# A change to a kernel

A Trainium2 kernel in Tile. Each change is traced through the code before it is run; then its result is given, and at the end why.

## The inputs

From the reference program:

~~~python
D_MODEL = 1024
BATCH = 1
SEQ = 1024
DEPTH = 1
MLA_HEADS = 4
MLA_NOPE = 128
MLA_ROPE = 64
MLA_V = 128
Q_LORA = D_MODEL // 4
KV_LORA = D_MODEL // 8
MLA_QK = MLA_NOPE + MLA_ROPE
MLA_WIDTH = MLA_HEADS * MLA_V
DIFF_HEADS = 4
DIFF_D = 64
DIFF_V = 2 * DIFF_D
DIFF_QK_WIDTH = DIFF_HEADS * 2 * DIFF_D
DIFF_WIDTH = DIFF_HEADS * DIFF_V
MIX_WIDTH = MLA_WIDTH + DIFF_WIDTH
IN_WIDTH = Q_LORA + KV_LORA + MLA_ROPE + 2 * DIFF_QK_WIDTH + DIFF_WIDTH
SPLITS = (Q_LORA, Q_LORA + KV_LORA, Q_LORA + KV_LORA + MLA_ROPE,
          Q_LORA + KV_LORA + MLA_ROPE + DIFF_QK_WIDTH,
          Q_LORA + KV_LORA + MLA_ROPE + 2 * DIFF_QK_WIDTH)
D_FF = 4 * D_MODEL
N_BUCKETS = 32
MAX_DISTANCE = 128
ROPE_THETA = 10000.0
EPS = 1e-6
Q_BLOCK = 128
HEAD_DIM = 64
MIX_WIDTH_2 = D_MODEL
POOL_WIDTH = MIX_WIDTH_2 // 4
POOL_GROUPS = 4
POOL_GROUP_DIM = POOL_WIDTH // POOL_GROUPS
POOL_WINDOWS = (2, 4, 8, 16)
FOX_WIDTH = MIX_WIDTH_2 // 2
FOX_HEADS = FOX_WIDTH // HEAD_DIM
def setup_inputs(seed=0):
    out = dict(first_inputs(seed))
    for name, value in second_inputs(seed + 1).items():
        if name != "x":
            out[name + "_2"] = value
    return out
def setup_inputs(seed=0):
    import zlib
    import numpy as np
    out = dict(_drawn_inputs(seed))
    spreads = {}
    factors = {'q_a_norm_w': 8.0,
     'kv_a_norm_w': 8.0,
     'mla_q_norm_w': 8.0,
     'mla_k_norm_w': 8.0,
     'diff_q_norm_w': 4.678,
     'diff_k_norm_w': 4.641,
     'lambda_k2': 2.771,
     'diff_out_norm_w': 5.084,
     'mlp_norm_w': 3.349,
     'mem_2': 2.961,
     'norm_g_2': 8.0,
     'pool_scale_2': 8.0,
     'fox_q_g_2': 8.0,
     'fox_k_g_2': 8.0,
     'mem_norm_g_2': 8.0,
     'w_mem_kv_2': 2.992,
     'mem_q_g_2': 8.0,
     'mem_k_g_2': 8.0}
    for name, (base, spread) in spreads.items():
        noise = np.random.default_rng([zlib.crc32(name.encode()), seed]).standard_normal(out[name].shape)
        drawn = base * np.exp(spread * noise) if base else spread * noise
        out[name] = __import__('jax').numpy.asarray(drawn.astype(out[name].dtype))
    for name, factor in factors.items():
        out[name] = (out[name] * factor).astype(out[name].dtype)
    return out
~~~

## The kernel

This version passes the check below. Parts that the changes do not touch are left out, as marked.

~~~python
import math
from contextlib import ExitStack
import concourse.bass as bass
import concourse.tile as tile
from concourse import mybir
from concourse.bass import ts
from concourse.masks import make_identity
from concourse._compat import with_exitstack
F32 = mybir.dt.float32
FR = mybir.dt.float32r
BF16 = mybir.dt.bfloat16
AF = mybir.ActivationFunctionType
ALU = mybir.AluOpType
AX = mybir.AxisListType
PSUM = bass.MemoryType.PSUM
DRAM = bass.MemoryType.DRAM
P = 128
S = 1024
D = 1024
NT = S // P
KT = D // P
EPS = 1e-6
DB = 1
LAM_INIT = 0.8 - 0.6 * math.exp(0.0)
TW = 1920
PK_ATTN, PK_QA, PK_KVA = 0, 8, 10
PK_MQN, PK_MQR, PK_MKN, PK_MKR = 11, 12, 13, 14
PK_DQ, PK_DK, PK_DO = 15, 16, 17
PK_MLP, PK_NG2, PK_MEMN = 18, 26, 34
PK_POOL = 42
PK_FQ, PK_FK, PK_EQ, PK_EK, PK_FQX = 44, 45, 46, 47, 48
PK_BF, PK_LAM = 49, 57
PK_N = 57 + 256
def bc(ap, axis, n):
    v = ap.unsqueeze(axis)
    shape = list(v.shape)
    shape[axis] = n
    return v.broadcast_to(shape)
@with_exitstack
def two_block_kernel(ctx: ExitStack, tc: tile.TileContext, a: dict, out: bass.AP):
# ... lines 41 to 43 left out
    class Pool_:
        def __init__(self, name, side=None, space=None):
            self.stack = ExitStack()
            kw = {} if space is None else {"space": space}
            self.pool = self.stack.enter_context(tc.tile_pool(name=name, bufs=1, side=side, reuse_waits="tile", **kw))
        def __call__(self, tag, shape, dtype=F32, bufs=1):
            return self.pool.tile([P, *shape] if shape[0] != -1 else list(shape[1:]), dtype, tag=tag, name=tag, bufs=bufs)
        def close(self):
            self.stack.close()
    class PsPools:
        def __init__(self, name, *tags):
            self.pools = [(t, Pool_(f"{name}{i}", space=PSUM)) for i, t in enumerate(tags)]
            self.rest = Pool_(f"{name}r", space=PSUM)
        def __call__(self, tag, *args, **kw):
            return next((p for t, p in self.pools if tag in t), self.rest)(tag, *args, **kw)
        def close(self):
            self.rest.close()
            for _, p in reversed(self.pools):
                p.close()
# ... lines 63 to 65 left out
    dr = ctx.enter_context(tc.tile_pool(name="dr", bufs=1, space=DRAM))
    def hi(dst, src, scale=1.0):
        act.activation(dst, src, AF.Copy, scale=scale)
    def lo(dst, src, h, scale=None):
        hf = h.bitcast(F32)
        if scale is None:
            dve.tensor_tensor(out=dst, in0=src, in1=hf, op=ALU.subtract)
        else:
            dve.scalar_tensor_tensor(out=dst, in0=src, scalar=scale, in1=hf, op0=ALU.mult, op1=ALU.subtract)
    def plo(dst, src, h):
        pool.tensor_tensor(out=dst, in0=src, in1=h.bitcast(F32), op=ALU.subtract)
    def mm3(ps, lh, ll, rh, rl, first, last, more=False):
        kw = {"skip_group_check": True} if more else {}
        pe.matmul(ps, lh, rh, start=first, stop=False, **kw)
        pe.matmul(ps, lh, rl, start=False, stop=False, **kw)
        pe.matmul(ps, ll, rh, start=False, stop=last, **kw)
    def rsqrt(sm, name, dst, v, n, mul=None, const=1.0):
        ln, y0, t = (sm(f"{name}_{x}", [n], bufs=2) for x in ("ln", "y0", "t"))
        act.activation(ln, v, AF.Ln)
        act.activation(y0, ln, AF.Exp, scale=-0.5)
        dve.tensor_tensor(out=t, in0=v, in1=y0, op=ALU.mult)
        dve.tensor_tensor(out=t, in0=t, in1=y0, op=ALU.mult)
        dve.tensor_scalar(out=t, in0=t, scalar1=-0.5 * const, scalar2=1.5 * const, op0=ALU.mult, op1=ALU.add)
        if mul is None:
            dve.tensor_tensor(out=dst, in0=t, in1=y0, op=ALU.mult)
        else:
            dve.scalar_tensor_tensor(out=dst, in0=y0, scalar=mul, in1=t, op0=ALU.mult, op1=ALU.mult)
    def scal(out_, in_, s1, op0, s2=None, op1=None):
        kw = {} if op1 is None else {"op1": op1}
        dve.tensor_scalar(out=out_, in0=in_, scalar1=s1, scalar2=s2, op0=op0, **kw)
    MUL, ADD, SUB = ALU.mult, ALU.add, ALU.subtract
# ... lines 97 to 102 left out
    do_g = cp("do_g", [1])
    def col(i, n=1, p0=0, p1=P):
        return pk[p0:p1, i : i + n]
    mh_scr = dr.tile([8, P, S], F32, name="mh_scr")
    ml_scr = dr.tile([8, P, S], F32, name="ml_scr")
    mrq_scr = dr.tile([2, 2, 2 * P, S], F32, name="mrq_scr")
    mrk_scr = dr.tile([2, 2 * P, S], F32, name="mrk_scr")
    dq_scr = dr.tile([2, 4, 2 * P, S], F32, name="dq_scr")
    dk_scr = dr.tile([4, 2 * P, S], F32, name="dk_scr")
    v_scr = dr.tile([8, 2, S, P], F32, name="v_scr")
    t_scr = dr.tile([4, 2048], F32, name="t_scr")
    k_scr = dr.tile([4, P * 2049], F32, name="k_scr")
    fq_scr = dr.tile([4, 2 * P, S], F32, name="fq_scr")
    fl_scr = dr.tile([4, P, S], F32, name="fl_scr")
    fk_scr = dr.tile([4, 2 * P, S], F32, name="fk_scr")
    fv_scr = dr.tile([8, S, P], F32, name="fv_scr")
    eq_scr = dr.tile([2, 2 * P, S], F32, name="eq_scr")
    xT_scr = dr.tile([2, 32, S], F32, name="xT_scr")
    x_scr = dr.tile([S, D], F32, name="x_scr")
    x1_scr = dr.tile([S, D], F32, name="x1_scr")
    a_scr = {(n, g): dr.tile([4, P, 512], F32, name=f"a_{n}_{g}") for n in ("L11", "L12", "L22", "S1", "S2", "S3", "S4") for g in range(4)}
    def put2(scr, z, t, us):
        z = z.bitcast(F32)
        if us is None:
            sync.dma_start(scr[:, :, ts(t, P)].rearrange("b p t -> p b t"), z)
            return
        v = scr.rearrange("b (p u) s -> u p b s", u=2)
        for u in us:
            sync.dma_start(v[u][:, :, ts(t, P)], z)
# ... lines 132 to 139 left out
    def load_raw(rp, w_ap, parts, kts=range(KT), bufs=8):
        rs = []
        for kt in kts:
            r = rp("wr", [512], bufs=bufs)
            n = 0
            for c0, m in parts:
                sync.dma_start(r[:, n : n + m], w_ap[kt * P : (kt + 1) * P, c0 : c0 + m])
                n += m
            rs.append((kt, r[:, :n]))
        return rs
    def split_w(wp, rs, gain, bufs=8):
        ws = []
        for kt, r in rs:
            n = r.shape[1]
            h = wp("wh", [512], FR, bufs=bufs)
            l = wp("wl", [512], FR, bufs=bufs)
            hi(h[:, :n], r, gain(kt))
            lo(l[:, :n], r, h[:, :n], gain(kt))
            ws.append((h, l))
        return ws
    def load_w(wp, w_ap, parts, gain, bufs=10, rbufs=3):
        return sum((split_w(wp, load_raw(wp, w_ap, parts, (kt,), rbufs), gain, bufs) for kt in range(KT)), [])
    def to_T(pst, src, th, tl, t, n=KT):
        for j in range(n):
            pe.transpose(pst[:, ts(j, P)], src[:, ts(j, P)], ident)
        pv = pst[:, : n * P].rearrange("p (j t) -> p j t", t=P)
        hi(th[:, :, ts(t, P)], pv)
        lo(tl[:, :, ts(t, P)], pv, th[:, :, ts(t, P)])
    def proj(pst, ws, aTh, aTl, t, n):
        for k, (h, l) in enumerate(ws):
            mm3(pst[:, :n], aTh[:, k, ts(t, P)], aTl[:, k, ts(t, P)], h[:, :n], l[:, :n], k == 0, k == len(ws) - 1)
        return pst
# ... lines 172 to 182 left out
    def rope(x4, t, tmp1, tmp2, h, eng=dve):
        eng.tensor_tensor(out=tmp1, in0=x4, in1=bc(cos[:, t, :], 1, h), op=MUL)
        eng.tensor_tensor(out=tmp2[:, :, 0:32], in0=x4[:, :, 32:64], in1=bc(sin[:, t, 0:32], 1, h), op=MUL)
        eng.tensor_tensor(out=tmp2[:, :, 32:64], in0=x4[:, :, 0:32], in1=bc(sin[:, t, 32:64], 1, h), op=MUL)
        eng.tensor_tensor(out=x4, in0=tmp1, in1=tmp2, op=ADD)
# ... lines 188 to 213 left out
    def load_x(t):
        xts.append(a0("xt", [KT, P], bufs=3))
        for j in (slice(0, KT),) if t else (slice(0, KT // 2), slice(KT // 2, KT)):
            sync.dma_start(xts[t][:, j], a["xT"][j.start * P : j.stop * P, ts(t, P)].rearrange("(k p) t -> p k t", p=P))
            if t == 0:
                split_x(t, j)
                for kt in range(j.start, j.stop):
                    wc.extend(split_w(wp, load_raw(ap_, w_in, ((0, 448),), (kt,)), g_attn))
    def split_x(t, j=slice(0, KT)):
        hi(xTh[:, j, ts(t, P)], xts[t][:, j])
        (lo if t < 2 else plo)(xTl[:, j, ts(t, P)], xts[t][:, j], xTh[:, j, ts(t, P)])
# ... lines 225 to 256 left out
    def load_up(name, w_ap, kt, c0, n, g):
        r = ap_("wr", [512], bufs=8)
        h = am(f"{name}h", [n], FR)
        l = am(f"{name}l", [n], FR)
        sync.dma_start(r[:, :n], w_ap[ts(kt, P), c0 : c0 + n])
        hi(h, r[:, :n], g)
        lo(l, r[:, :n], h, g)
        return h, l
# ... lines 265 to 326 left out
    def load_oh(ab, j):
        ohs.append(ab("oh", [-1, 32, 512], bufs=2))
        sync.dma_start(ohs[-1], a["c_onehot"][:, ts(j, 512)])
    def bias_row(ab, j):
        oh = ohs.pop(0)
        if j < 2:
            load_oh(ab, j + 2)
        pst = ps("bias", [512])
        pe.matmul(pst[:4, :], relb, oh, start=True, stop=True)
        br = oh[:4, :]
        act.activation(br, pst[:4, :], AF.Copy)
        act.dma_start(t_scr[:, ts(j, 512)], br)
# ... lines 339 to 420 left out
    def load_v(vs, scr):
        for u, v in enumerate(vs):
            pool.dma_start(v, scr[u].rearrange("(t p) d -> p t d", p=P))
    def pT(p, pth, ptl, j, n=NT):
        for b0 in range(0, n, 4):
            m = min(4, n - b0)
            pt = ps("pt", [512], bufs=2)
            for b in range(m):
                pe.transpose(pt[:, ts(b, P)], p[:, ts(b0 + b, P)], ident)
            pv = pt[:, : m * P].rearrange("p (b q) -> p b q", q=P)
            hi(pth[:, b0 : b0 + m, ts(j, P)], pv)
            lo(ptl[:, b0 : b0 + m, ts(j, P)], pv, pth[:, b0 : b0 + m, ts(j, P)])
    def av(kp, vh, vl, pth, ptl):
        po = ps("av", [512])
        for k in range(NT):
            mm3(po[:, :256], vh[:, k, :], vl[:, k, :], pth[:, k, :], ptl[:, k, :], k == 0, k == NT - 1)
        ot = kp("ot", [256])
        act.activation(ot, po[:, :256], AF.Copy)
        return ot
    def back(ot):
        pt = ps("bt", [512])
        for j in range(2):
            pe.transpose(pt[:, ts(j, P)], ot[:, ts(j, P)], ident)
        return pt
    class MLA:
        def __init__(self, h):
            self.h, self.q = h, [None, None]
        def prep(self):
            h = self.h
            self.k = [pml("K", [S], FR, bufs=6) for _ in range(3)]
            for z, src in zip(self.k, (mh_scr, ml_scr)):
                pool.dma_start(z, src[4 + h])
            pool.dma_start(self.k[2], mrk_scr[h // 2, ts(h % 2, P), :])
            self.v = [pml("V", [NT, P], FR, bufs=4) for _ in range(2)]
            load_v(self.v, v_scr[h])
        def prep_q(self, c):
            h = self.h
            self.q[c] = q = [pml("Q", [512], FR, bufs=8) for _ in range(4)]
            for z, src in zip(q, (mh_scr, ml_scr)):
                pool.dma_start(z, src[h, :, ts(c, 512)])
            for u in range(2):
                pool.dma_start(q[2 + u], mrq_scr[u, h // 2, ts(h % 2, P), ts(c, 512)])
# ... lines 463 to 484 left out
            def values():
                ot.append(av(pmx, *v, *pt))
            def finish():
                po = back(ot[0])
                dve.reciprocal(rs, rs)
                for i in range(2):
                    scal(o_t[t - 1 + i][:, ts(h, P)], po[:, ts(i, P)], rs[:, i : i + 1], MUL)
            return (lambda: pT(p, *pt, j), values, finish) if j else (lambda: pT(p, *pt, j),)
    class Diff:
        def __init__(self, h):
            self.h, self.q = h, [None, None]
        def prep(self):
            h = self.h
            kv = pdf if h % 2 else pde
            self.v = [kv("V", [NT, P], FR, bufs=2) for _ in range(2)]
            self.k = [kv("K", [S], FR, bufs=2) for _ in range(2)]
            for m in range(2):
                pool.dma_start(self.k[m], dk_scr[h, ts(m, P), :])
            load_v(self.v, v_scr[4 + h])
            self.bt = pdf("bt", [TW])
            sync.dma_start(self.bt, k_scr[h][0 : P * 2048].rearrange("(p m) -> p m", m=2048)[:, 127 : 127 + TW])
        def prep_q(self, c):
            self.q[c] = []
            for m in range(2):
                qs = [pdf("Q", [512], FR, bufs=8) for _ in range(2)]
                for u in range(2):
                    pool.dma_start(qs[u], dq_scr[u, self.h, ts(m, P), ts(c, 512)])
                self.q[c].append(qs)
        def scores(self, t):
            h, j = self.h, t % 2
            if j == 0:
                self.pt = (pdf("PTh", [NT, 256], FR), pdf("PTl", [NT, 256], FR))
                self.rs = sm("drs", [2], bufs=3)
            qs = ts(t % 4, P)
            pm = []
            s1 = sm("ds1", [1], bufs=3)
            sums = (self.rs[:, j : j + 1], s1)
            for m in range(2):
                s = ps("sc", [1024], bufs=2)
                for n in range(2):
                    sl = ts(n, 512)
                    qh, ql = self.q[t // 4][m]
                    pe.matmul(s[:, sl], qh[:, qs], self.k[m][:, sl], start=True, stop=False)
                    pe.matmul(s[:, sl], ql[:, qs], self.k[m][:, sl], start=False, stop=True)
                p = pdf(f"P{m}", [S], bufs=2)
                mx = sm(f"dmx{m}", [1], bufs=3)
                b0 = 896 - P * t
                dve.tensor_tensor_reduce(out=p, in0=s, in1=self.bt[:, b0 : b0 + S], scale=-1.0, scalar=3.0e38, op0=ADD, op1=ALU.min, accum_out=mx)
                act.activation(p, p, AF.Exp, bias=mx, scale=-1.0, accum_out=sums[m])
                pm.append(p)
            cc = sm("dcc", [1], bufs=3)
            dve.reciprocal(s1, s1)
            dve.scalar_tensor_tensor(out=cc, in0=sums[0], scalar=lam_n, in1=s1, op0=MUL, op1=MUL)
            if h == 3 and t >= 2:
                dve.scalar_tensor_tensor(out=pm[0], in0=pm[1], scalar=cc, in1=pm[0], op0=MUL, op1=ADD)
            else:
                act.activation(pm[1], pm[1], AF.Copy, scale=cc)
                pool.tensor_tensor(out=pm[0], in0=pm[0], in1=pm[1], op=ADD)
            pt, rs, v = self.pt, self.rs, self.v
            ot = []
            def values():
                ot.append(av(pdf, *v, *pt))
            def finish():
                po = back(ot[0])
                ss = sm("dss", [2], bufs=2)
                for i in range(2):
                    jk = pdf("jk", [P])
                    act.activation(jk, po[:, ts(i, P)], AF.Square, accum_out=ss[:, i : i + 1])
                e = sm("de", [2], bufs=2)
                dve.tensor_tensor(out=e, in0=rs, in1=rs, op=MUL)
                dve.scalar_tensor_tensor(out=e, in0=e, scalar=EPS * P, in1=ss, op0=MUL, op1=ADD)
                r = sm("dr", [2], bufs=2)
                rsqrt(sm, "dr", r, e, 2, const=math.sqrt(P))
                for i in range(2):
                    scal(o_t[t - 1 + i][:, 512 + P * h : 512 + P * (h + 1)], po[:, ts(i, P)], r[:, i : i + 1], MUL)
            return (lambda: pT(pm[0], *pt, j), values, finish) if j else (lambda: pT(pm[0], *pt, j),)
    def interleave(streams, ahead=4):
        plan = {}
        def at(slot, order, f):
            if f is not None:
                plan.setdefault(slot, []).append((order, len(plan.get(slot, [])), f))
        for s0, order, later, heads, *skips in streams:
            skips = skips[0] if skips else ()
            free = [s for s in range(s0, s0 + NT * len(heads) + len(skips)) if s not in skips]
            for k, hd in enumerate(heads):
                slots = free[NT * k : NT * (k + 1)]
                at(slots[0] - ahead, 0, hd.prep)
                pairs = getattr(hd, "pairs", range(NT // 2))
                for c in range(2):
                    at(slots[min(2 * n for n, pr in enumerate(pairs) if pr // 2 == c)] - 1, 1, lambda hd=hd, c=c: hd.prep_q(c))
                for n in range(NT):
                    def scores(hd=hd, t=2 * pairs[n // 2] + n % 2, slot=slots[n], later=later):
                        for (lag, o), f in zip(later, hd.scores(t)):
                            at(slot + lag, o, f)
                    at(slots[n], order, scores)
        slot = min(plan)
        while slot <= max(plan):
            done = set()
            while True:
                todo = [x for x in sorted(plan.get(slot, []), key=lambda x: x[:2]) if x[1] not in done]
                if not todo:
                    break
                done.add(todo[0][1])
                todo[0][2]()
            slot += 1
    B1, B2 = [0, 5.7, 1, 4, 3, 6], [1, 4.5, 2, 4, 3, 3.5]
    lt_ = lambda f: [(f[0], f[1]), (f[2], f[3]), (f[4], f[5])]
    interleave([(0, 5.5, lt_(B1), [MLA(h) for h in range(4)]), (6 - 0, 5.7, lt_(B2), [Diff(h) for h in range(4)], range(12, 12 + 0))], 3)
    sm.close()
    pdf.close()
    pde.close()
    pmx.close()
    pmp.close()
    pml.close()
    ps.close()
    def sub(out_, a_, b_, eng=None):
        (eng or dve).tensor_tensor(out=out_, in0=a_, in1=b_, op=SUB)
    HK = KT // 2
    pr = Pool_("pr", "right")
    ph = Pool_("ph", "right")
    T_ = {"R22": (ph("R22h", [HK, 512], FR), ph("R22l", [HK, 512], FR))}
    r1h, r1l = ph("r1h", [KT, 512], FR), ph("r1l", [KT, 512], FR)
    r1 = lambda k0: (r1h[:, k0 : k0 + HK], r1l[:, k0 : k0 + HK])
    T_["R11"], T_["R21"] = r1(0), r1(HK)
    NG = 16
    w_up, w_down = a["w_up"][0], a["w_down"][0]
    du = Pool_("du", "right")
    phr = Pool_("phr", "right")
    hraw = [phr(f"hraw{i}", [KT, 512]) for i in range(2)]
    t_raw = hraw[0][:, :HK], hraw[1][:, :HK], hraw[1][:, HK:], hraw[0][:, HK:]
    def norm(xn, sm, x1, junk=None):
        ss = sm("nss", [1], bufs=2)
        act.activation(xn if junk is None else junk, x1, AF.Square, accum_out=ss)
        scal(ss, ss, 1.0 / D, MUL, EPS, ADD)
        r = sm("nr", [1], bufs=2)
        rsqrt(sm, "nr", r, ss, 1)
        scal(xn, x1, r, MUL)
        return xn
    def load_w_out(ws, p, rp, w_ap, gain, kts=range(KT), bufs=2, w=D):
        for kt in kts:
            h = p(f"woh{kt}", [D], FR)
            l = p(f"wol{kt}", [D], FR)
            g = gain(kt)
            for n in range(D // w):
                r = rp("wor", [w], bufs=bufs)
                sync.dma_start(r, w_ap[ts(kt, P), ts(n, w)])
                hi(h[:, ts(n, w)], r, 1.0 if g is None else g)
                if g is None and 5 >> kt & 1:
                    plo(l[:, ts(n, w)], r, h[:, ts(n, w)])
                else:
                    lo(l[:, ts(n, w)], r, h[:, ts(n, w)], g)
            ws.append((h, l))
    cw = Pool_("cw")
    wo = []
    c0 = Pool_("c0")
    rp = Pool_("cr")
    load_w_out(wo, cw, rp, a["w_out"][0], lambda k: None if k < 4 else do_g, bufs=3, w=512)
    rp.close()
    cx = Pool_("cx")
    sm = Pool_("csm")
    pu = Pool_("dups", space=PSUM)
    ps = ps_pool("cps", ("hT",))
    ps.rest.close()
    ps_o, ps_l = Pool_("cpo", space=PSUM), Pool_("cpl", space=PSUM)
    oT, xns = [], []
    def turn_o(t):
        if t % 2:
            z = pr("R11", [2, KT, P], FR)
            oT.append((z[:, 0], z[:, 1]))
        else:
            oT.append(tuple(c0(x, [KT, P], FR) for x in ("mTh", "mTl")))
        to_T(ps_o("oT", [1024]), o_t[t], *oT[t], 0)
    def turn_h(t, prio=ExitStack):
        pst = ps("hT", [1024])
        for j in range(KT):
            pe.transpose(pst[:, ts(j, P)], xns[t][:, ts(j, P)], ident)
        with prio():
            _turn_h(t, pst)
    def _turn_h(t, pst):
        half, sl = t // 4, ts(t % 4, P)
        raw = hraw[half][:, :, sl]
        dve.tensor_tensor(out=raw, in0=pst.rearrange("p (j t) -> p j t", t=P), in1=bc(col(PK_MLP, 8), 2, P), op=MUL)
        if half == 0:
            hi(r1h[:, :, sl], raw)
            lo(r1l[:, :, sl], raw, r1h[:, :, sl])
        else:
            h, l = T_["R22"]
            hi(h[:, :, sl], raw[:, HK:])
            t1, t3, t2, t4 = (z[:, :, sl] for z in t_raw)
            sub(t1, t3, t1)
            lo(l[:, :, sl], raw[:, HK:], h[:, :, sl])
            sub(t3, t2, t3)
            sub(t2, t2, t1)
            sub(t4, t4, t2)
    def left(src):
        m = px_n[0]
        z = px(f"x{m % 6 if m < 14 else (m - 12) % NT}", [2, HK, P], FR)
        px_n[0] += 1
        hi(z[:, 0], src)
        lo(z[:, 1], src, z[:, 0])
        return z
    class Up:
        def __init__(self, g):
            self.g = g
            self.L = {}
        def load(self, i):
            g = self.g
            r = (du if i == 1 else du2)(f"ur{i}{g % 2}", [KT, P])
            (sync if g else pool).dma_start(r, w_up[:, ts(2 * g + i - 1, P)].rearrange("(k p) f -> p k f", p=P))
            for j in (1, 2):
                self.L[i, j] = r[:, HK * (j - 1) : HK * j]
        def P(self, n):
            L, g = self.L, self.g
            if n == 5:
                self.S1 = de("S1", [HK, P])
                dve.tensor_tensor(out=self.S1, in0=L[2, 1], in1=L[2, 2], op=ADD)
            elif n == 6:
                self.S2 = de("S2", [HK, P])
                sub(self.S2, self.S1, L[1, 1])
            elif n == 7:
                self.S3 = de("S3", [HK, P])
                sub(self.S3, L[1, 1], L[2, 1])
            elif n == 3:
                self.S4 = de("S4", [HK, P])
                sub(self.S4, L[1, 2], self.S2)
            src = {1: lambda: L[1, 1], 2: lambda: L[1, 2], 3: lambda: self.S4, 4: lambda: L[2, 2], 5: lambda: self.S1,
                   6: lambda: self.S2, 7: lambda: self.S3}[n]()
            z = left(src)
            rh, rl = T_[{1: "R11", 2: "R21", 3: "R22", 4: "T4", 5: "T1", 6: "T2", 7: "T3"}[n]]
            if n == 1:
                self.X = pu("X", [512], bufs=2)
            elif n == 2:
                self.Z = (ps if g > 1 else ps_z)("Z", [512], bufs=2)
            elif n == 5:
                self.Y = ps("Y", [512], bufs=2)
            pst = {1: "X", 6: "X", 7: "X", 4: "X", 5: "Y", 3: "Y", 2: "Z"}[n]
            pst = getattr(self, pst)
            for k in range(HK):
                mm3(pst, z[:, 0, k], z[:, 1, k], rh[:, k], rl[:, k], k == 0 and n in (1, 2, 5), k == HK - 1, n in (3, 4, 6, 7))
            if n == 1:
                self.p1 = de("p1", [512], bufs=2) if g > 1 else first["p1"][:, g]
                act.activation(self.p1, pst, AF.Copy)
            elif n == 2:
                self.a11 = self.out(self.p1, pst, "a11")
            elif n == 5:
                self.p5 = da("p5", [512])
                act.activation(self.p5, pst, AF.Copy)
            elif n == 6:
                self.u2 = da("u2", [512])
                act.activation(self.u2, pst, AF.Copy)
            elif n == 7:
                self.a22 = self.out(self.p5, pst, "a22")
                self.spill(self.a22, "L22")
            elif n == 3:
                a12 = self.out(self.u2, pst, "a12")
                s3 = da("s3", [512])
                sub(s3, self.a11, a12)
                self.spill(s3, "S3")
                dve.tensor_tensor(out=a12, in0=a12, in1=self.a22, op=ADD)
                self.spill(a12, "S1")
                self.s2 = da("s2", [512])
                sub(self.s2, a12, self.a11)
                self.spill(self.s2, "S2")
            elif n == 4:
                a21 = self.out(None, pst, "a21")
                self.spill(a21, "L12")
                s4 = da("s4", [512])
                sub(s4, a21, self.s2)
                self.spill(s4, "S4")
        def out(self, sb, pst, name):
            z = first[name][:, self.g] if name in first and self.g < 2 else da(name, [512], bufs=2)
            if sb is None:
                act.activation(z, pst, AF.Relu)
            else:
                dve.tensor_tensor(out=z, in0=sb, in1=pst, op=ADD)
                act.activation(z, z, AF.Relu)
            act.activation(z, z, AF.Square)
            if name == "a11":
                self.spill(z, "L11")
            return z
        def spill(self, z, name):
            pool.dma_start(a_scr[name, self.g // 4][self.g % 4], z)
    def up(seq):
        for g, n in seq:
            if g not in ups:
                ups[g] = Up(g)
                ups[g].load(1)
                ups[g].load(2)
            ups[g].P(n)
    px_n = [0]
    ups = {0: Up(0), 1: Up(1)}
    for u in ups.values():
        u.load(1)
    turn_o(0)
    for t in range(NT):
        if t + 1 < NT:
            turn_o(t + 1)
        x1 = px(f"x{t}", [D])
        pool.dma_start(x1, x_in[ts(t, P), :])
        mh, ml = oT[t]
        for n in range(2):
            pst = ps_l("lin", [512], bufs=2)
            for k in range(KT):
                mm3(pst, mh[:, k, :], ml[:, k, :], wo[k][0][:, ts(n, 512)], wo[k][1][:, ts(n, 512)], k == 0, k == KT - 1)
                if t and n == 1 and k == 3:
                    turn_h(t - 1)
            dve.tensor_tensor(out=x1[:, ts(n, 512)], in0=pst, in1=x1[:, ts(n, 512)], op=ADD)
        pool.dma_start(x1_scr[ts(t, P), :], x1)
        xn = cx("xn", [D], bufs=1) if t < NT - 1 else c0("mTh", [KT, P]).rearrange("p k t -> p (k t)")
        with tc.high_priority():
            xns.append(norm(xn, sm, x1))
    ps_l.close()
    ps_o.close()
    ps_z = Pool_("dpz", space=PSUM)
    first = {n: px(f"x{i}", [2, 512]) for n, i in (("p1", 6), ("a11", 7))}
    up([(0, 1), (0, 2), (1, 1)])
    turn_h(NT - 1, tc.high_priority)
    up([(1, 2)])
    ps_z.close()
    ps.pools[0][1].close()
    sm.close()
    cx.close()
    c0.close()
    cw.close()
    du2 = Pool_("du2")
    dt = Pool_("dt")
    ps = ps_pool("dps")
    for name in ("T1", "T2", "T3", "T4"):
        T_[name] = dt(f"{name}h", [HK, 512], FR), dt(f"{name}l", [HK, 512], FR)
    def split_h(name, raw, sl):
        h, l = T_[name]
        hi(h[:, :, sl], raw[:, :, sl])
        lo(l[:, :, sl], raw[:, :, sl], h[:, :, sl])
    seven = (1, 2, 5, 6, 7, 3, 4)
    for g in range(2):
        ups[g].load(2)
    for n, i in ((1, 0), (2, 2), (3, 1), (4, 3)):
        for t in range(4):
            split_h(f"T{n}", t_raw[i], ts(t, P))
    phr.close()
    de = Pool_("de")
    da = Pool_("da", "right")
    up([(0, 5), (1, 5)] + [(0, n) for n in seven[3:]] + [(1, n) for n in seven[3:]])
    for g in range(2, NG):
        up([(g, n) for n in seven])
    ps.close()
    da.close()
    de.close()
    dt.close()
    du2.close()
    du.close()
    ph.close()
    phr = Pool_("phw", "right")
    dd = Pool_("dd")
    dd1 = Pool_("dd1")
    acc_p = Pool_("dacc")
    sm = Pool_("dsm")
    ps = ps_pool("dps2")
    r12 = [phr(x, [4, 512]) for x in ("R12", "R22", "T1", "T2")]
    R0 = {(1, 2): r12[0], (2, 2): r12[1], (1, 1): pr("R11", [4, 512]), (2, 1): phr("R21", [4, 512])}
    x1_t = [None] * NT
    g_t = []
    acc = {n: [acc_p(f"acc{n}_{i}", [512]) for i in range(4)] for n in (1, 5, 6)}
    def norm2(t, junk):
        with tc.high_priority():
            norm(x1_t[t], sm, x1_t[t], junk)
    def turn2(t, pst):
        for n in range(2):
            j = slice(4 * n, 4 * n + 4)
            to_T(pst(), x1_t[t][:, ts(n, 512)], h3h[:, j], h3l[:, j], t, 4)
    def spill2(t, n):
        pool.dma_start(x_scr[ts(t, P), ts(n, 512)], x1_t[t][:, ts(n, 512)])
    def pair(tag, src):
        h, l = ((dd1 if tag == "W1" else dd)(f"{tag}{x}", [4, 512], FR) for x in "hl")
        hi(h, src)
        lo(l, src, h)
        return h, l
    names = {1: "L11", 2: "L12", 3: "S4", 4: "L22", 5: "S1", 6: "S2", 7: "S3"}
    x22 = {}
    lastg = 4096 // 1024 - 1
    for g in range(lastg + 1):
        R = {} if g else R0
        for j in (1, 2) if g else ():
            for l in (1, 2):
                R[j, l] = (pr if j == l == 1 else phr)(f"R{j}{l}", [4, 512])
        def load_R(j, l):
            src = w_down[ts(g, 1024), ts(l - 1, 512)].rearrange("(q u p) d -> u p q d", u=2, p=P)
            sync.dma_start(R[j, l], src[j - 1])
        for m, n in enumerate((1, 2, 5, 6, 3, 7, 4)):
            sa = phr("sa", [4, 512], bufs=2)
            if n < 3:
                load_R(n, 1)
            sync.dma_start(sa, a_scr[names[n], g].rearrange("q p t -> p q t"))
            if n == 1:
                w = R[1, 1]
                if g:
                    load_R(1, 2)
            elif n == 2:
                w = R[2, 1]
                load_R(2, 2)
                if g == 0:
                    load_R(1, 2)
                    for t in range(NT):
                        x1_t[t] = px(f"x{t}", [D])
                    for t in range(4):
                        pool.dma_start(x1_t[t][:, 0:512], x1_scr[ts(t, P), 0:512])
                    for t in range(4):
                        pool.dma_start(x1_t[t][:, 512:1024], x1_scr[ts(t, P), 512:1024])
                    for t in range(4, NT):
                        pool.dma_start(x1_t[t][:, 0:512], x1_scr[ts(t, P), 0:512])
            elif n == 5:
                w = t1 = phr("T1", [4, 512]) if g else r12[2]
                sub(t1, R[1, 2], R[1, 1])
            elif n == 6:
                w = t2 = phr("T2", [4, 512]) if g else r12[3]
                sub(t2, R[2, 2], t1)
            elif n == 7:
                w = R[1, 2]
                sub(w, R[2, 2], R[1, 2])
            elif n == 3:
                w = R[2, 2]
            else:
                w = R[2, 1]
                sub(w, t2, R[2, 1])
            with tc.high_priority() if g == 0 and n == 1 else ExitStack():
                wh, wl = pair(f"W{(7 * g + m) % 3}", w)
                ah, al = pair(f"A{(7 * g + m) % 2}", sa)
            for i in range(4):
                pst = ps("dn", [512], bufs=4)
                for q in range(4):
                    mm3(pst, ah[:, q, ts(i, P)], al[:, q, ts(i, P)], wh[:, q], wl[:, q], q == 0, q == 3)
                if n in acc:
                    z = acc[n][i]
                else:
                    z = x1_t[i + 4 * (n in (4, 7))][:, ts(int(n in (3, 7)), 512)]
                if g == 0 and n in (1, 5, 6, 7):
                    act.activation(z, pst, AF.Copy)
                    continue
                dve.tensor_tensor(out=z, in0=z, in1=pst, op=SUB if n == 4 else ADD)
                if g < lastg:
                    continue
                x1i, x2i = x1_t[i], x1_t[4 + i]
                c11, c12, c21, c22 = x1i[:, 0:512], x1i[:, 512:1024], x2i[:, 0:512], x2i[:, 512:1024]
                def add(z, y):
                    dve.tensor_tensor(out=z, in0=z, in1=y, op=ADD)
                if n == 1:
                    add(c11, z)
                    add(acc[6][i], z)
                    x22[i] = acc_p(f"acc1_{i}", [512])
                    sync.dma_start(x22[i], x1_scr[ts(4 + i, P), 512:1024])
                elif n == 2:
                    spill2(i, 0)
                elif n == 5:
                    add(c12, z)
                    add(z, x22[i])
                elif n == 6:
                    add(c12, z)
                    add(c22, z)
                elif n == 3:
                    spill2(i, 1)
                    norm2(i, ps("jk", [D]))
                elif n == 7:
                    add(c21, z)
                    add(c22, acc[5][i])
                    spill2(4 + i, 1)
                elif n == 4:
                    if i == 0:
                        phr.close()
                        pr.close()
                        ph = Pool_("ph3", "right")
                        h3h, h3l = ph("hTh", [KT, S], FR), ph("hTl", [KT, S], FR)
                    spill2(4 + i, 0)
                    norm2(4 + i, ps("jk", [D]))
                    turn2(i, lambda: pu("X", [512], bufs=2))
                    g_t.append(px(f"x{i}", [D]))
    ps.close()
    pu.close()
    sm.close()
    acc_p.close()
    dd1.close()
    dd.close()
    py = Pool_("py")
    ctx.callback(py.close)
    aTh = py("aTh", [2, S], FR)
    aTl = py("aTl", [2, S], FR)
    ekh, ekl = py("ekh", [4, 256], FR), py("ekl", [4, 256], FR)
    ev = [py(f"ev{t}", [4, 2, 64], FR) for t in range(2)]
    tri, ones = g_t[0][:, 768:896], g_t[0][:, 896:1024]
    ii = g_t[1][:, 768:832]
    identb, cmask = g_t[1][:, 832:896].bitcast(BF16), g_t[1][:, 896:960].bitcast(BF16)
    pool.dma_start(ii, a["c_ii"])
    w2 = a["w_in_2"][0]
    g2 = lambda k: col(PK_NG2 + k)
    wp = Pool_("ewp", "right")
    WR = 5
    parts = [(w2, ((512, 512),)), (w2, ((1024, 512),)), (w2, ((2048, 8), (2568, 256))), (a["w_mem_kv_2"][0], ((0, 512),)),
             (w2, ((0, 512),)), (w2, ((2056, 512),)), (w2, ((1536, 512),)), (w2, ((2824, 256),))]
    raws = []
    def load_part():
        if len(raws) < len(parts):
            raws.append(load_raw(wp, *parts[len(raws)], bufs=WR))
    def part_w(i, gain=g2):
        return split_w(wp, raws[i], gain, 9)
    load_part()
    gp_ = Pool_("egp", "right")
    sm = Pool_("esm", "right")
    ps = ps_pool("eps", ("qkT", "cum", "cuT"))
    def lin():
        return ps("lin", [512], bufs=4 + 0)
    def h64(ap):
        return ap.rearrange("p (h d) -> p h d", d=64)
    ep = Pool_("ep1")
    mem0 = [[gp_(x, [512], FR, bufs=2) for _ in range(2)] for x in ("ge", "gy")]
    cm_f = ep("cm", [P])
    pool.dma_start(cm_f, a["c_cmask"])
    pool.dma_start(tri, a["c_tri"])
    pool.memset(ones, 1.0)
    pool.tensor_copy(identb, ident)
    pool.tensor_copy(cmask, cm_f)
    def head_norm(ep, pst, c0, nh, tag, r0=None):
        n = nh * 64
        sq = ep("hsq", [512 if nh > 4 else 256])
        act.activation(sq[:, :n], pst[:, c0 : c0 + n], AF.Square)
        ss = sm(f"{tag}ss", [nh], bufs=2)
        dve.tensor_reduce(out=ss, in_=h64(sq[:, :n]), axis=AX.X, op=ADD)
        if r0 is not None:
            scal(ss, ss, r0, MUL, r0, MUL)
        scal(ss, ss, 1.0 / 64, MUL, EPS, ADD)
        r = sm(f"{tag}r", [nh], bufs=2)
        rsqrt(sm, f"{tag}r", r, ss, nh, mul=r0)
        return r
    def spill_T(ep, st, n, gain, scrs, t):
        pt = ps("qkT", [512], bufs=2)
        for j in range(n):
            pe.transpose(pt[:, ts(j, P)], st[:, ts(j, P)], ident)
        th, tl = ep("sTh", [512], FR, bufs=2), ep("sTl", [512], FR, bufs=2)
        w = n * P
        hi(th[:, :w], pt[:, :w], gain)
        lo(tl[:, :w], pt[:, :w], th[:, :w], gain)
        for z, dsts in zip((th, tl), scrs):
            z = z[:, :w].rearrange("p (h t) -> p h t", t=P)
            for scr, us in dsts:
                put2(scr, z, t, us)
    memT, rms = [], []
    def load_mem(t):
        hs, ls = [], []
        for n in range(2):
            r = wp("wr", [512], bufs=WR)
            sync.dma_start(r.rearrange("p (k t) -> p k t", t=P), a["memT"][512 * n : 512 * (n + 1), ts(t, P)].rearrange("(k p) t -> p k t", p=P))
            h = ep(f"memTh{n}", [512], FR) if t else mem0[0][n]
# ... lines 1035 to 1071 left out
    for t in range(NT):
# ... lines 1073 to 1077 left out
        L = sm("fL", [8], bufs=2)
# ... lines 1079 to 1129 left out
    def silu(ep, dst, pst, n):
        d = ep("ge", [512], bufs=2)[:, :n]
        y = ep("gy", [512], bufs=2)[:, :n]
        act.activation(d, pst, AF.Exp, scale=-1.0)
        scal(d, d, 1.0, ADD, 3.0e38, ALU.min)
        act.activation(y, d, AF.Ln)
        act.activation(y, y, AF.Exp, scale=-1.0)
        dve.tensor_tensor(out=d, in0=d, in1=y, op=MUL)
        dve.scalar_tensor_tensor(out=d, in0=d, scalar=-2.0, in1=y, op0=ADD, op1=MUL)
        dve.scalar_tensor_tensor(out=dst, in0=d, scalar=-1.0, in1=pst, op0=MUL, op1=MUL)
    ep = Pool_("ep2")
    ws = part_w(4)
    PAD = 16
# ... lines 1143 to 1159 left out
        def shadd(dst, src, w, p0=0):
            dve.tensor_tensor(out=dst[p0:P, PAD:], in0=src[p0:P, PAD:], in1=src[p0:P, PAD - w : PAD - w + S], op=ADD)
# ... lines 1162 to 1175 left out
    def pool_map(i, dh, dl):
        for n in range(2):
            sl = ts(n, 512)
            pst = lin()
            mm3(pst, wplh[:, i, :], wpll[:, i, :], dh[:, sl], dl[:, sl], True, True)
            dve.tensor_tensor(out=gt[:, i, sl], in0=gt[:, i, sl], in1=pst, op=MUL)
        hi(aTh[:, i, :], gt[:, i, :])
        lo(aTl[:, i, :], gt[:, i, :], aTh[:, i, :])
    kt_ = {}
    class Fox:
        def __init__(self, h):
            self.h, self.q, self.k1 = h, [None, None], None
            self.x = "xy"[h % 2]
            self.pairs = [int(c) for c in {"x": "2310", "y": "0231"}[self.x]]
        def prep_k(self):
            h, x = self.h, self.x
            kq = kx if x == "x" else kt_["y"]
            self.k1 = kq(f"K1{x}", [S], FR, bufs=2)
            self.k2 = kq(f"K2{x}", [S], FR, bufs=2)
            pool.dma_start(self.k1, fk_scr[h // 2, ts(h % 2, P), :])
            pool.dma_start(self.k2[0:64, :], fk_scr[h // 2].rearrange("(p u) s -> u p s", u=2)[0, ts(h % 2, 64), :])
            pool.dma_start(self.k2[64:68, :], xT_scr[1, 4 * h : 4 * h + 4, :])
        def prep(self):
            h, x = self.h, self.x
            if self.k1 is None:
                self.prep_k()
            if self.q[self.pairs[0] // 2] is None:
                self.prep_q(self.pairs[0] // 2)
            self.vv = kt_[x](f"V{x}", [NT, P], FR, bufs=2)
            pool.dma_start(self.vv, fv_scr[h].rearrange("(t p) d -> p t d", p=P))
        def prep_q(self, c):
            h, x = self.h, self.x
            if self.q[c] is not None:
                return
            kq = kx if x == "x" else kt_["y"]
            q1 = kq(f"Q1{x}", [512], FR, bufs=2)
            q2 = kq(f"Q2{x}", [512], FR, bufs=2)
            self.q[c] = (q1, q2)
            pool.dma_start(q1, fq_scr[h // 2, ts(h % 2, P), ts(c, 512)])
            pool.dma_start(q2[0:64, :], fl_scr[h // 2, ts(h % 2, 64), ts(c, 512)])
            pool.dma_start(q2[64:68, :], xT_scr[0, 4 * h : 4 * h + 4, ts(c, 512)])
# ... lines 1217 to 1239 left out
            def values():
                po = ps("av", [512])
                for k in range(i + 1):
                    pe.matmul(po[:, :256], vv[:, k, :], pt[0][:, k, :], start=(k == 0), stop=False)
                    pe.matmul(po[:, :256], vv[:, k, :], pt[1][:, k, :], start=False, stop=(k == i))
                ot.append(from_ps(x, po, 256))
# ... lines 1246 to 1302 left out
    def out64(tag, ot, n, y0, t0, rs):
        pt = ps("bt", [512])
        for j in range(n):
            pe.matmul(pt[:, ts(j, 64)], ot[:, ts(j, P)], ii, start=True, stop=True)
        dve.reciprocal(rs, rs)
        for j in range(n):
            yv = g_t[t0 + j][:, y0 : y0 + 64]
            dve.scalar_tensor_tensor(out=yv, in0=pt[:, ts(j, 64)], scalar=rs[:, j : j + 1], in1=yv, op0=MUL, op1=MUL)
    def from_ps(tag, po, w):
        ot = kt_[tag](f"ot{tag}", [w])
        act.activation(ot, po[:, :w], AF.Copy)
        return ot
# ... lines 1315 to 1328 left out
        def turn():
            for k in range(2):
                pt = ps("pt", [512], bufs=2)
                for j in range(4):
                    pe.transpose(pt[:, ts(j, P)], p[:, 256 * j + P * k : 256 * j + P * (k + 1)], ident)
                hi(pth[:, k, :], pt)
                lo(ptl[:, k, :], pt, pth[:, k, :])
        def values():
            po = ps("av", [512])
            for k in range(2):
                vv = ev[k][:, h, :, :].rearrange("p u d -> p (u d)")
                pe.matmul(po, vv, pth[:, k, :], start=(k == 0), stop=False)
                pe.matmul(po, vv, ptl[:, k, :], start=False, stop=(k == 1))
            ot.append(from_ps("e", po, 512))
        return turn, values, lambda: out64("e", ot[0], 4, 512 + 64 * h, 4 * c, rs)
    class Mem:
        def load(self, n):
            if n < 8:
                self.q = kt_["e"]("eq", [512], FR, bufs=2)
                pool.dma_start(self.q, eq_scr[n // 4, ts(n // 2 % 2, P), ts(n % 2, 512)])
        def prep(self):
            self.load(0)
        def prep_q(self, c):
            pass
        def scores(self, n):
            q = self.q
            self.load(n + 1)
            return mem_unit(n // 2, n % 2, q)
# ... lines 1357 to 1375 left out
    def turn_m(t):
        u = int(order.index(t) > 1 and order.index(t) % 2)
        mT[t] = gp("mTh", [6, P], FR, bufs=2), gp("mTl", [6, P], FR, bufs=2)
        to_T(ps(f"oT{u}", [1024]), g_t[t], *mT[t], 0, 6)
# ... lines 1380 to 1401 left out
def _host(inputs):
# ... lines 1403 to 1405 left out
    def cols(i, name, n):
        pk[:, i : i + n] = f[name][0].reshape(n, P).T
# ... lines 1408 to 1410 left out
    for i, j, name in ((PK_MQN, PK_MQR, "mla_q_norm_w"), (PK_MKN, PK_MKR, "mla_k_norm_w")):
        pk[:, i] = f[name][0][:128]
        pk[:, j] = np.tile(f[name][0][128:], 2)
    pk[:, PK_DQ] = np.tile(f["diff_q_norm_w"][0], 2)
    pk[:, PK_DK] = np.tile(f["diff_k_norm_w"][0], 2)
# ... lines 1416 to 1420 left out
    for i, name in ((PK_FQ, "fox_q_g_2"), (PK_FK, "fox_k_g_2"), (PK_EQ, "mem_q_g_2")):
        pk[:, i] = np.tile(f[name][0], 2)
# ... lines 1423 to 1449 left out
_INS = ["x", "w_in", "w_uq", "w_ukv", "w_out", "w_up", "w_down", "rel_bias", "mem_2", "w_in_2", "w_pool_2", "w_mem_kv_2",
        "w_out_2", "pk", "c_cos", "c_sin", "c_onehot", "c_tri", "c_pfix", "c_cmask", "c_ii", "xT", "memT"]
def kernel(**inputs):
# ... lines 1453 to 1457 left out
    for name in _INS:
        v = f[name]
        arrays[f"in_{name}_dram"] = v
        args[name] = nc.dram_tensor(f"in_{name}_dram", v.shape, mybir.dt.from_np(v.dtype), kind="ExternalInput").ap()
    out = nc.dram_tensor("out_0_dram", (1, S, D), F32, kind="ExternalOutput").ap()
# ... lines 1463 to 1467 left out
~~~

## The check

Each version is built for the chip and then run in the instruction-level simulator with its race detector on. The run must end, and the outputs must be finite and agree with the reference within bounds. A version can fail by a data race, a semaphore race, a deadlock, NaN or inf, wrong values, a read of memory that it has not written, or a refusal by the build. The simulator fills memory that was never written with NaN and refuses most reads of bytes that still belong to an earlier tile. Tile gives a tile its slot at its first write; tiles of one tag take their slots in the order in which the code first writes them, while other ready work may be reordered; a deadlock over slots is found when the kernel is built.

## Change 1, to the kernel above

~~~diff
--- before.py
+++ after.py
@@ -696,16 +696,16 @@
         def P(self, n):
             L, g = self.L, self.g
             if n == 5:
-                self.S1 = de("S1", [HK, P])
+                self.S1 = de[1, 4]("S1", [HK, P])
                 dve.tensor_tensor(out=self.S1, in0=L[2, 1], in1=L[2, 2], op=ADD)
             elif n == 6:
-                self.S2 = de("S2", [HK, P])
+                self.S2 = de[2, 3]("S2", [HK, P])
                 sub(self.S2, self.S1, L[1, 1])
             elif n == 7:
-                self.S3 = de("S3", [HK, P])
+                self.S3 = de[2, 3]("S3", [HK, P])
                 sub(self.S3, L[1, 1], L[2, 1])
             elif n == 3:
-                self.S4 = de("S4", [HK, P])
+                self.S4 = de[2, 3]("S3", [HK, P])
                 sub(self.S4, L[1, 2], self.S2)
             src = {1: lambda: L[1, 1], 2: lambda: L[1, 2], 3: lambda: self.S4, 4: lambda: L[2, 2], 5: lambda: self.S1,
                    6: lambda: self.S2, 7: lambda: self.S3}[n]()
@@ -722,7 +722,7 @@
             for k in range(HK):
                 mm3(pst, z[:, 0, k], z[:, 1, k], rh[:, k], rl[:, k], k == 0 and n in (1, 2, 5), k == HK - 1, n in (3, 4, 6, 7))
             if n == 1:
-                self.p1 = de("p1", [512], bufs=2) if g > 1 else first["p1"][:, g]
+                self.p1 = dp("p1", [512], bufs=2) if g > 1 else first["p1"][:, g]
                 act.activation(self.p1, pst, AF.Copy)
             elif n == 2:
                 self.a11 = self.out(self.p1, pst, "a11")
@@ -806,8 +806,9 @@
     cx.close()
     c0.close()
     cw.close()
+    dt = Pool_("dt")
+    de = {(2, 3): Pool_("de0"), (1, 4): Pool_("de1")}
     du2 = Pool_("du2")
-    dt = Pool_("dt")
     ps = ps_pool("dps")
     for name in ("T1", "T2", "T3", "T4"):
         T_[name] = dt(f"{name}h", [HK, 512], FR), dt(f"{name}l", [HK, 512], FR)
@@ -822,16 +823,18 @@
         for t in range(4):
             split_h(f"T{n}", t_raw[i], ts(t, P))
     phr.close()
-    de = Pool_("de")
+    dp = Pool_("dp")
     da = Pool_("da", "right")
     up([(0, 5), (1, 5)] + [(0, n) for n in seven[3:]] + [(1, n) for n in seven[3:]])
     for g in range(2, NG):
         up([(g, n) for n in seven])
     ps.close()
     da.close()
-    de.close()
+    dp.close()
+    du2.close()
+    de[1, 4].close()
+    de[2, 3].close()
     dt.close()
-    du2.close()
     du.close()
     ph.close()
     phr = Pool_("phw", "right")
~~~

### Trace

1. The diff, hunk by hunk.
 - `P(self, n)`, first part: `S1` moves from pool `de` to `de[1, 4]`. `S2` and `S3` move to `de[2, 3]`. `S4` also moves to `de[2, 3]`, now under tag `"S3"`, so it shares one slot with S3. All are `[HK, P]` F32, 4·128·4 = 2048 bytes per partition.
 - `n == 1`: `p1` (`[512]`, two slots) comes from `dp` instead of `de` when `g > 1`.
 - Pool opening: `dt` now opens before `du2`. Pools `de0` and `de1` open between them, while `phr` is still open.
 - After `phr.close()`: `dp` opens where `de` did.
 - Closing: `dp`, `du2`, `de[1, 4]`, `de[2, 3]`, `dt`. PSUM pools, shapes and DMA endpoints are untouched.

2. Names. `de = {(2, 3): Pool_("de0"), (1, 4): Pool_("de1")}` has exactly the keys that `de[1, 4]` and `de[2, 3]` build, since Python forms tuples from them. Is anything called before it is bound? `up([(0, 1), (0, 2), (1, 1)])` and `up([(1, 2)])` run before `de` and `dp` exist. They use only n = 1 and n = 2 with g = 0 or 1. For n = 1 the expression picks `first["p1"][:, g]` and never evaluates `dp`; n = 2 touches neither. `(0, 5)`, the first user of `de`, follows all the openings. `dp` is first called at g = 2, after `dp = Pool_("dp")`.

3. Stack order. Left side, opened in order: dt, de0, de1, du2, dp. Closed: `dp.close()`, `du2.close()`, `de[1, 4].close()` (de1), `de[2, 3].close()` (de0), `dt.close()`. That is last in, first out. Right side: `phr` closes before `da` opens, and later da, du, ph close in that order, as before. `ps` is PSUM and separate.

4. Space. The new fact is that de0 and de1 exist while `phr` is open. `du` already receives its `ur1` tiles after `phr` was opened above it on the same side, so a pool's room is best counted from its opening. Bytes per partition during the `split_h` stage:
 - `pr`: R11 `[2, KT, P]`, 8192.
 - `ph`: R22h, R22l at 8192 each and r1h, r1l at 16384 each, 49152.
 - `du`: ur10 and ur11 at 4096, 8192.
 - `phr`: two `hraw` at 16384, 32768.
 - `px`: x0 to x7 at 4096, 32768.
 - `dt`: eight tiles of 8192, 65536.
 - `du2`: 8192.
 - Sum before the change: 204800. With de0 (S2, S3) 4096 and de1 (S1) 2048: 210944.
 The limit is about 208 KiB per partition, as the Trainium skill's SBUF page gives it, so about 1,900 bytes remain for constants, some of whose allocations are left out. That is close, so a comparison is needed.

5. The comparison is the peak of the passing code, in its `up` stage after `phr` closed:
 - pr, ph, du, px, dt, du2: 172032.
 - old `de`: four S tiles 8192 plus p1 4096, 12288.
 - `da`: p5, u2, s3, s2, s4 at 2048 give 10240; a11, a22, a12, a21 with two slots each give 16384; together 26624.
 - Sum: 210944.
 This equals the new peak of step 4 to the byte, and the constants are the same set at both moments. The old version built with that sum, so the new one has the same room. The new `up` stage is 172032 + 6144 + 4096 + 26624 = 208896, smaller than before. Putting S4 in S3's slot is what keeps the early stage at the old peak.

6. S3 and S4 in one slot. The order within a group is `seven = (1, 2, 5, 6, 7, 3, 4)`. At n = 7, `sub(self.S3, L[1, 1], L[2, 1])` writes and `left(src)` reads through `hi` (ScalarE) and `lo` (VectorE). At n = 3, `sub(self.S4, L[1, 2], self.S2)` is the second tile of the tag. Does anything read S3 after n = 3? `self.S3` appears only in the n = 7 entry of `src`, and `left` copies it into `z`, so the matmuls read `z`. S3 is thus free once `hi` and `lo` end, and Tile orders S4's write behind both. S4 is read only by `left` at n = 3. The shape and dtype match S3's.

7. Slots over groups. First list: (0,5), (1,5), (0,6), (0,7), (0,3), (0,4), (1,6), (1,7), (1,3), (1,4). The `"S3"` tag is first written as S3 of g0, S4 of g0, S3 of g1, S4 of g1; each waits only on readers earlier in the code. S2 of g1 waits for `sub(self.S4, ...)` of g0 at (0,3), also earlier. For g = 2, and again for a middle group such as 8 and the last, 15, S3 waits on the previous group's S4 in `left`. No cycle.

8. S1 is different: it has one slot, and (1,5) writes S1 of g1 before (0,6) reads S1 of g0 in code order. Can that lock up? The g1 add waits for `sub(self.S2, self.S1, L[1, 1])` of g0. That sub needs S1 of g0, the g0 load and S2's slot, none held by (1,5). Behind it, `left` at (0,6) has m = 6, tag x0, while (1,5) has m = 5, tag x5; the sub's group accumulates in its own `X`. Tags differ, so the ready sub can be scheduled ahead of the add. The S2 and S1 tags being in separate pools adds no edge from (0,6) back to (1,5).

9. New addresses. With dt lowest, T tiles lie over the 64 KiB of `wo`; de0 lies over `mTh`, de1 and the start of du2 over `mTl`, the rest of du2 over `xn` and `csm`. Who last used those bytes? The `lin` matmuls, `norm`, the `turn_h` calls and, for the bytes past those pools, `load_w_out`, all issued in the code before the new tiles' first writes. Tile therefore adds release waits, `reuse_waits="tile"` included, and they point backwards only. `ups[g].load(2)` may wait on `xn`'s readers and starts its DMA afterwards, on gpsimd for g = 0 and sync for g = 1. `dp` and `da` may cover old `hraw` bytes, whose last readers are the `split_h` calls before `phr.close()`.

10. Engines and numbers. Every moved tile stays an SBUF F32 operand written by VectorE or ScalarE, starting at partition 0, and the arithmetic is unchanged. p1 keeps two slots: `self.out(self.p1, ...)` at n = 2 reads it before the next group but one rewrites it. The pool names de0, de1, dp clash with no printed pool.

11. Weighing. No fault was met. The riskiest new access is S4's write into S3's slot, closed by `z = left(src)`, which copies S3 before n = 3. The residual risk is SBUF room while `phr` lives, which rests on equality with the old peak. The forecast is a pass.

Verdict before the run: it passes the check (chance of passing: 88 in 100).

### Result

The version passed the check.

## Why change 1 passed

A near version was refused by the build:

~~~text
ValueError: Not enough space for pool "du2" with 8 kb per partition, max_allocated=0 in MemoryType.SB. There was 6.90625 kb per partition left
  Pool allocated at kernel.py:48
  line 1467, in kernel: two_block_kernel(tc, args, out)
  line 52, in close: self.stack.close()
~~~

From that version to this one:

~~~diff
--- before.py
+++ after.py
@@ -706,5 +706,5 @@
                 sub(self.S3, L[1, 1], L[2, 1])
             elif n == 3:
-                self.S4 = de[1, 4]("S4", [HK, P])
+                self.S4 = de[2, 3]("S3", [HK, P])
                 sub(self.S4, L[1, 2], self.S2)
             src = {1: lambda: L[1, 1], 2: lambda: L[1, 2], 3: lambda: self.S4, 4: lambda: L[2, 2], 5: lambda: self.S1,
~~~

The tightest point is SBUF space while `phr` is still open. The change opens `de0` and `de1` before `phr.close()`, so the S tiles now sit beside the two `hraw` tiles (32768 bytes) and the eight T tiles (65536 bytes).

What keeps it inside is `self.S4 = de[2, 3]("S3", [HK, P])`. S4 takes S3's slot, so `de0` holds two 2048-byte slots and `de1` one, 6 KiB in all.

The near version wrote `de[1, 4]("S4", [HK, P])`, which makes `de1` two slots and the total 8 KiB. The build then refused `du2`, which needs 8 kb, with 6.90625 kb left. That is 1.09375 kb short; giving back S4's 2 KiB leaves 8.90625 kb, and `du2` fits with 0.90625 kb over. The rule, that pools open together must fit in a partition, comes from the message.

Sharing the slot is sound because S3's only reader is `left(src)` at n = 7, which copies it into `z` before n = 3 writes S4.

On a chip. No chip run of this version is shown, and a pass in the simulator leaves that open.

The trace in hindsight. The forecast was right. Steps 4 to 6 decided it: the early total of 210944 bytes equals the old `up` peak, the closing words of step 5 name the shared slot as what holds it there, and step 6 shows that the sharing is safe. The near version confirms the space risk.

One phrase is false, step 9's "the rest of du2 over `xn` and `csm`". `mTh` and `mTl` are 4096 bytes each and `de0` is 4096, and `cw` holds eight `woh` and eight `wol` tiles of 4096, 65536 bytes, so the placing over `wo`, `mTh` and `mTl` agrees; the remainder does not: `de1` and `du2` are 10240 bytes over `mTl` (4096) and `xn` (4096), which leaves 2048 past `xn`, more than the printed `csm` tiles fill.

The result settles the doubt over room.

To carry over. When a pool is opened earlier, add up the partition at the new moment with everything still open there, and compare it with the old peak; when two tiles are merged into one tag to fit, check that the first tile's last reader comes before the second's first write.
